# Deferred per-head work in the value and query projection loops: queue depth, issue point and the buffers that hold the convolution result

A Trainium2 kernel in Tile, reviewed for correctness before it was run.

## The reference

~~~python
import math
import jax, jax.numpy as jnp
from jax import lax
import numpy as np
D_MODEL = 1024
BATCH = 1
SEQ = 512
DEPTH = 1
N_META = 16
GDN_HEADS = 8
GDN_DK = 128
GDN_DV = 128
CONV_WIDTH = 4
CHUNK = 64
ATT_HEADS = 8
ATT_KV_HEADS = 2
ATT_HD = 128
ATT_GROUP = ATT_HEADS // ATT_KV_HEADS
IDX_HEADS = 8
IDX_HD = 64
TOPK_MAX = 256
Q_BLOCK = 128
ROPE_THETA = 10000.0
D_FF = 4 * D_MODEL
EPS = 1e-6
GDN_QK_W = GDN_HEADS * GDN_DK
GDN_V_W = GDN_HEADS * GDN_DV
ATT_Q_W = ATT_HEADS * ATT_HD
ATT_KV_W = ATT_KV_HEADS * ATT_HD
SPLITS = (GDN_QK_W, GDN_QK_W, GDN_V_W, GDN_V_W, GDN_HEADS, GDN_HEADS,
          ATT_Q_W, ATT_KV_W, ATT_KV_W, IDX_HEADS * IDX_HD, IDX_HD, IDX_HEADS,
          D_MODEL, D_MODEL)
N_IN = sum(SPLITS)
kernel_name = "hybrid_gdn_dsa_gated_block"
def _rmsnorm(x, g):
    xf = x.astype(jnp.float32)
    y = xf * lax.rsqrt(jnp.mean(xf * xf, axis=-1, keepdims=True) + EPS)
    return (y * g.astype(jnp.float32)).astype(x.dtype)
def _l2norm(x):
    return x * lax.rsqrt(jnp.sum(x * x, axis=-1, keepdims=True) + EPS)
def _rope_tables(pos, dim):
    inv = ROPE_THETA ** (-jnp.arange(0, dim, 2, dtype=jnp.float32) / dim)
    ang = pos.astype(jnp.float32)[:, None] * inv[None, :]
    return jnp.cos(ang), jnp.sin(ang)
def _apply_rope(x, cos, sin):
    half = x.shape[-1] // 2
    xf = x.astype(jnp.float32)
    x1, x2 = xf[..., :half], xf[..., half:]
    c = cos[None, :, None, :]
    s = sin[None, :, None, :]
    return jnp.concatenate([x1 * c - x2 * s, x2 * c + x1 * s], axis=-1).astype(x.dtype)
def _causal_conv(x, w):
    K = w.shape[0]
    T = x.shape[1]
    xp = jnp.pad(x, ((0, 0), (K - 1, 0), (0, 0)))
    y = xp[:, 0:T] * w[0]
    for j in range(1, K):
        y = y + xp[:, j:j + T] * w[j]
    return y
def _gated_delta_rule(q, k, v, beta, g):
    B_, T_, H, dk = q.shape
    dv = v.shape[-1]
    C = CHUNK
    pad = (-N_META) % C
    tail = (-(T_ + pad)) % C
    def padf(a):
        return jnp.pad(a, [(0, 0), (pad, tail)] + [(0, 0)] * (a.ndim - 2))
    q, k, v, beta, g = padf(q), padf(k), padf(v), padf(beta), padf(g)
    N = (T_ + pad + tail) // C
    def vec_chunks(a):
        return a.reshape(B_, N, C, H, a.shape[-1]).transpose(0, 3, 1, 2, 4)
    def sc_chunks(a):
        return a.reshape(B_, N, C, H).transpose(0, 3, 1, 2)
    q, k, v = vec_chunks(q), vec_chunks(k), vec_chunks(v)
    beta, g = sc_chunks(beta), sc_chunks(g)
    gc = jnp.cumsum(g, axis=-1)
    tri_incl = jnp.tril(jnp.ones((C, C), dtype=bool))
    tri_strict = jnp.tril(jnp.ones((C, C), dtype=bool), -1)
    decay = jnp.exp(jnp.where(tri_incl, gc[..., :, None] - gc[..., None, :], -jnp.inf))
    kb = k * beta[..., None]
    A = jnp.where(tri_strict, jnp.einsum('bhncd,bhnsd->bhncs', kb, k) * decay, 0.0)
    eye = jnp.eye(C, dtype=jnp.float32)
    Tm = lax.linalg.triangular_solve(A + eye, jnp.broadcast_to(eye, A.shape),
                                     left_side=True, lower=True, unit_diagonal=True)
    u = jnp.einsum('bhncs,bhnse->bhnce', Tm, v * beta[..., None])
    w = jnp.einsum('bhncs,bhnsd->bhncd', Tm, kb * jnp.exp(gc)[..., None])
    attn = jnp.einsum('bhncd,bhnsd->bhncs', q, k) * decay
    q_dec = q * jnp.exp(gc)[..., None]
    k_tail = k * jnp.exp(gc[..., -1:] - gc)[..., None]
    g_last = jnp.exp(gc[..., -1])
    def to_scan(a):
        return jnp.moveaxis(a, 2, 0)
    xs = (to_scan(q_dec), to_scan(attn), to_scan(u), to_scan(w), to_scan(k_tail), to_scan(g_last))
    def step(S, inp):
        qe, at, u_i, w_i, kt, gl = inp
        v_new = u_i - jnp.einsum('bhcd,bhde->bhce', w_i, S)
        o = jnp.einsum('bhcd,bhde->bhce', qe, S) + jnp.einsum('bhcs,bhse->bhce', at, v_new)
        S = S * gl[..., None, None] + jnp.einsum('bhcd,bhce->bhde', kt, v_new)
        return S, o
    S0 = jnp.zeros((B_, H, dk, dv), jnp.float32)
    _, o = lax.scan(step, S0, xs)
    o = o.transpose(1, 0, 3, 2, 4).reshape(B_, N * C, H, dv)
    return o[:, pad:pad + T_]
def _gdn_branch(q, k, v, z, b_raw, a_raw, conv_w, a_log, dt_bias, norm_w):
    B_, T_, _ = q.shape
    dt = q.dtype
    qkv = jax.nn.silu(_causal_conv(jnp.concatenate([q, k, v], axis=-1), conv_w))
    q, k, v = jnp.split(qkv, [GDN_QK_W, 2 * GDN_QK_W], axis=-1)
    q = q.reshape(B_, T_, GDN_HEADS, GDN_DK).astype(jnp.float32)
    k = k.reshape(B_, T_, GDN_HEADS, GDN_DK).astype(jnp.float32)
    v = v.reshape(B_, T_, GDN_HEADS, GDN_DV).astype(jnp.float32)
    q = _l2norm(q) * (GDN_DK ** -0.5)
    k = _l2norm(k)
    beta = jax.nn.sigmoid(b_raw.astype(jnp.float32))
    g = -jnp.exp(a_log.astype(jnp.float32)) * jax.nn.softplus(a_raw.astype(jnp.float32) + dt_bias.astype(jnp.float32))
    o = _gated_delta_rule(q, k, v, beta, g)
    zf = z.reshape(B_, T_, GDN_HEADS, GDN_DV).astype(jnp.float32)
    o = _rmsnorm(o, norm_w) * jax.nn.silu(zf)
    return o.reshape(B_, T_, GDN_V_W).astype(dt)
def _dsa_branch(q, k, v, qi, ki, wi, rope_att, rope_idx, n_visible):
    B_, T_, _ = q.shape
    cos_a, sin_a = rope_att
    cos_i, sin_i = rope_idx
    q = _apply_rope(q.reshape(B_, T_, ATT_HEADS, ATT_HD), cos_a, sin_a)
    k = _apply_rope(k.reshape(B_, T_, ATT_KV_HEADS, ATT_HD), cos_a, sin_a)
    v = v.reshape(B_, T_, ATT_KV_HEADS, ATT_HD)
    qi = _apply_rope(qi.reshape(B_, T_, IDX_HEADS, IDX_HD), cos_i, sin_i)
    ki = _apply_rope(ki.reshape(B_, T_, 1, IDX_HD), cos_i, sin_i)[:, :, 0]
    wi = wi * ((IDX_HEADS * IDX_HD) ** -0.5)
    kv = jnp.concatenate([k, v], axis=-1)
    topk = min(TOPK_MAX, n_visible // 4)
    nb = -(-T_ // Q_BLOCK)
    Tq = nb * Q_BLOCK
    def to_blocks(a):
        a = jnp.pad(a, [(0, 0), (0, Tq - T_)] + [(0, 0)] * (a.ndim - 2))
        return jnp.moveaxis(a.reshape((B_, nb, Q_BLOCK) + a.shape[2:]), 1, 0)
    key_pos = jnp.arange(T_, dtype=jnp.int32)
    def block(args):
        qb, qib, wib, posb = args
        s = jnp.einsum('bqhd,bsd->bqhs', qib, ki)
        s = jnp.einsum('bqhs,bqh->bqs', jax.nn.relu(s), wib).astype(jnp.float32)
        s = jnp.where(key_pos[None, None, :] <= posb[None, :, None], s, -jnp.inf)
        _, idx = lax.top_k(s, topk)
        kv_sel = jax.vmap(lambda a, i: a[i])(kv, idx)
        k_sel, v_sel = jnp.split(kv_sel, 2, axis=-1)
        qg = qb.reshape(B_, Q_BLOCK, ATT_KV_HEADS, ATT_GROUP, ATT_HD)
        logits = jnp.einsum('bqgrd,bqkgd->bqgrk', qg, k_sel).astype(jnp.float32) * (ATT_HD ** -0.5)
        valid = (idx <= posb[None, :, None])[:, :, None, None, :]
        p = jax.nn.softmax(jnp.where(valid, logits, -jnp.inf), axis=-1).astype(v.dtype)
        o = jnp.einsum('bqgrk,bqkgd->bqgrd', p, v_sel)
        return o.reshape(B_, Q_BLOCK, ATT_Q_W)
    pos_blocks = jnp.arange(Tq, dtype=jnp.int32).reshape(nb, Q_BLOCK)
    out = lax.map(block, (to_blocks(q), to_blocks(qi), to_blocks(wi), pos_blocks))
    return jnp.moveaxis(out, 0, 1).reshape(B_, Tq, ATT_Q_W)[:, :T_]
def setup_inputs(seed: int = 0) -> dict:
    key = jax.random.key(seed)
    ks = jax.random.split(key, 20)
    f32 = jnp.float32
    def nrm(k, shape, scale):
        return jax.random.normal(k, shape, f32) * scale
    def gain(k, shape):
        return 1.0 + 0.02 * jax.random.normal(k, shape, f32)
    dt = jnp.exp(jax.random.uniform(ks[5], (DEPTH, GDN_HEADS), f32, math.log(1e-3), math.log(1e-1)))
    return {
        "x": jax.random.normal(ks[0], (BATCH, SEQ, D_MODEL), f32),
        "meta_tokens": nrm(ks[1], (N_META, D_MODEL), 1.0),
        "pre_mix_norm": gain(ks[2], (DEPTH, D_MODEL)),
        "w_in": nrm(ks[3], (DEPTH, D_MODEL, N_IN), D_MODEL ** -0.5),
        "conv_w": nrm(ks[4], (DEPTH, CONV_WIDTH, 2 * GDN_QK_W + GDN_V_W), CONV_WIDTH ** -0.5),
        "a_log": jnp.log(jax.random.uniform(ks[6], (DEPTH, GDN_HEADS), f32, 1.0, 16.0)),
        "dt_bias": jnp.log(jnp.expm1(dt)),
        "gdn_norm": gain(ks[7], (DEPTH, GDN_DV)),
        "w_branch_gdn": nrm(ks[8], (DEPTH, GDN_V_W, D_MODEL), GDN_V_W ** -0.5),
        "w_branch_dsa": nrm(ks[9], (DEPTH, ATT_Q_W, D_MODEL), ATT_Q_W ** -0.5),
        "w_out": nrm(ks[10], (DEPTH, D_MODEL, D_MODEL), D_MODEL ** -0.5),
        "post_mix_norm": gain(ks[11], (DEPTH, D_MODEL)),
        "pre_mlp_norm": gain(ks[12], (DEPTH, D_MODEL)),
        "w_up": nrm(ks[13], (DEPTH, D_MODEL, D_FF), D_MODEL ** -0.5),
        "w_down": nrm(ks[14], (DEPTH, D_FF, D_MODEL), D_FF ** -0.5),
        "post_mlp_norm": gain(ks[15], (DEPTH, D_MODEL)),
    }
def reference(x, meta_tokens, pre_mix_norm, w_in, conv_w, a_log, dt_bias, gdn_norm,
              w_branch_gdn, w_branch_dsa, w_out, post_mix_norm, pre_mlp_norm, w_up, w_down,
              post_mlp_norm):
    B_, L, _ = x.shape
    meta = jnp.broadcast_to(meta_tokens.astype(x.dtype)[None], (B_, N_META, D_MODEL))
    h = jnp.concatenate([meta, x], axis=1)
    T_ = h.shape[1]
    pos = jnp.arange(T_, dtype=jnp.int32)
    rope_att = _rope_tables(pos, ATT_HD)
    rope_idx = _rope_tables(pos, IDX_HD)
    split_at = [int(i) for i in np.cumsum(SPLITS)[:-1]]
    for l in range(DEPTH):
        n = _rmsnorm(h, pre_mix_norm[l])
        proj = jnp.einsum('btd,dn->btn', n, w_in[l])
        (gq, gk, gv, gz, gb, ga, aq, ak, av, iq, ik, iw, gate_a, gate_b) = jnp.split(proj, split_at, axis=-1)
        y_gdn = _gdn_branch(gq, gk, gv, gz, gb, ga, conv_w[l], a_log[l], dt_bias[l], gdn_norm[l])
        y_dsa = _dsa_branch(aq, ak, av, iq, ik, iw, rope_att, rope_idx, L)
        merged = (jax.nn.sigmoid(gate_a) * jnp.einsum('btv,vd->btd', y_gdn, w_branch_gdn[l])
                  + jax.nn.sigmoid(gate_b) * jnp.einsum('btv,vd->btd', y_dsa, w_branch_dsa[l]))
        mix = jnp.einsum('btd,de->bte', merged, w_out[l])
        h = h + _rmsnorm(mix, post_mix_norm[l])
        n2 = _rmsnorm(h, pre_mlp_norm[l])
        u = jnp.square(jax.nn.relu(jnp.einsum('btd,df->btf', n2, w_up[l])))
        h = h + _rmsnorm(jnp.einsum('btf,fd->btd', u, w_down[l]), post_mlp_norm[l])
    return h[:, N_META:]
_drawn_inputs = setup_inputs
def setup_inputs(seed=0):
    import zlib
    import numpy as np
    out = dict(_drawn_inputs(seed))
    spreads = {}
    factors = {'gdn_norm': 3.797, 'post_mix_norm': 3.79, 'pre_mlp_norm': 13.824, 'post_mlp_norm': 17.705}
    for name, (base, spread) in spreads.items():
        noise = np.random.default_rng([zlib.crc32(name.encode()), seed]).standard_normal(out[name].shape)
        drawn = base * np.exp(spread * noise) if base else spread * noise
        out[name] = __import__('jax').numpy.asarray(drawn.astype(out[name].dtype))
    for name, factor in factors.items():
        out[name] = (out[name] * factor).astype(out[name].dtype)
    return out
~~~

## The kernel before

This version passed the check below.

Parts that the change does not touch are left out, as marked.

~~~python
import math
from contextlib import ExitStack
import numpy as np
import concourse.bass as bass
import concourse.tile as tile
from concourse import mybir
from concourse._compat import with_exitstack
F32 = mybir.dt.float32
F32R = mybir.dt.float32r
I32 = mybir.dt.int32
AF = mybir.ActivationFunctionType
ALU = mybir.AluOpType
AX = mybir.AxisListType
PSUM = bass.MemoryType.PSUM
DRAM = bass.MemoryType.DRAM
P = 128
D = 1024
KT = D // P
NM = 16
L = 512
T = NM + L
HT = T // 2
NH = 8
NT = L // P
DFF = 4096
EPS = 1e-6
BIG = 1e30
TOPK = 128
IDX_H = 8
IDX_D = 64
S4 = {"a": 4 * T, "b": 4 * L}
@with_exitstack
def hybrid_block(ctx: ExitStack, tc: tile.TileContext, io: dict):
    nc = tc.nc
    V, S, G, TE = nc.vector, nc.scalar, nc.gpsimd, nc.tensor
    def pool(name, bufs=1, stack=ctx, **kw):
        return stack.enter_context(tc.tile_pool(name=name, bufs=bufs, **kw))
# ... lines 38 to 49 left out
    def ptile(name, p=None):
        return (p or pp).tile([P, 512], F32, tag="ps", name=name)
    def stile(name):
        return ptile(name, sp)
    def const(name, shape, dt=F32, tag=None):
        return cst.tile(shape, dt, tag=tag or name, name=name)
# ... lines 56 to 58 left out
    tri1 = wk.tile([P, 2, P], F32, tag="tb", name="tri1", bufs=2)
# ... lines 60 to 73 left out
    def wload(src, n, name, room=None):
        raw = wp.tile([P, 1024], F32, tag="raw", name=f"raw_{name}", bufs=2)
        nc.sync.dma_start(raw[:, :n], src)
        if room is None:
            room = [wp.tile([P, 1024], F32R, tag="hl", name=f"{x}_{name}", bufs=5) for x in ("hi", "lo")]
        hi, lo = room
        S.copy(hi[:, :n], raw[:, :n])
        V.tensor_tensor(lo[:, :n], raw[:, :n], f(hi[:, :n]), ALU.subtract)
        return hi, lo
    def rsqrt(out, a, shape, tag):
        p, n = shape
        y, t, h = (wk.tile([P, 40], F32, tag=f"rs_{x}", name=f"{x}_{tag}")[:p, :n] for x in "yth")
# ... lines 86 to 99 left out
    nhi = npool.tile([P, KT, T], F32R, name="nhi")
    nlo = npool.tile([P, KT, T], F32R, name="nlo")
    rb = const("rb", [P, T])
    sqs = wk.tile([P, T], F32, tag="ca", name="sqs", bufs=2)
    xr = slots.tile([P, KT, T], F32, tag="s1", name="xr")
    sq = [slots.tile([P, 4096], F32, tag=("s5", "s6")[x], name=f"sq{x}")[:, : 4 * T].rearrange("p (k t) -> p k t", t=T) for x in range(2)]
    for k in range(KT):
# ... lines 107 to 111 left out
        if k in (0, 2, 4):
            G.tensor_tensor(sq[k // 4][:, k % 4, :], xr[:, k, :], xr[:, k, :], ALU.mult)
        else:
            S.activation(sq[k // 4][:, k % 4, :], xr[:, k, :], AF.Square)
        if k:
            V.tensor_tensor(sqs, sqs if k > 1 else sq[0][:, 0, :], sq[k // 4][:, k % 4, :], ALU.add)
    def token_scales():
        ssn = stile("ssn")
# ... lines 120 to 128 left out
        def rows():
            pb, pc = stile("pb"), stile("pc")
            for t in range(5):
                c, n = tokcols(t)
                dg = wk.tile([P, P], F32, tag="cb", name=f"dg{t}", bufs=2)
# ... lines 134 to 141 left out
    marks, todo = [], []
    def later(keep=0, part=None):
        while len(todo) > keep:
            if part is None:
# ... lines 146 to 149 left out
    def proj_a(w, name, moving=None, m=P, full=True, first=0):
# ... lines 151 to 153 left out
        n2 = (T - first) // 2
        parts = [(ptile(f"pa_{name}_{i}"), first + i * n2, n2) for i in range(2)] if full else [(ptile(f"pa_{name}"), 0, L)]
        for pt, c, n in parts:
            for k in range(KT):
                ws, ms = slice(k * m, (k + 1) * m), slice(base + c, base + c + n)
# ... lines 159 to 161 left out
                if k == KT - 1:
                    marks.append(mark)
        return parts
    misc = const("misc", [96, T])
    G.memset(misc[64:96, :], 0.0)
# ... lines 167 to 175 left out
    rn, scale_rows = token_scales()
    rn3 = rn.rearrange("p (a o) -> p a o", o=1)
    V.tensor_tensor(sc[:, 1:5, :], scp[:, 0:128].rearrange("p (a b) -> p a b", b=32), rn3[:, 1:5].to_broadcast([P, 4, 32]), ALU.mult)
    V.tensor_scalar(sc[:NM, 0, :], scp[:NM, 128:160], rn[:NM, 0:1], None, ALU.mult)
    scale_rows()
    def small(name, n=5):
        return const(name, [P, n, NH])
    beta, gg, t1, t2, t3 = (small(x) for x in ("beta", "gg", "t1", "t2", "t3"))
    S.activation(t1, sc[:, :, 0:8], AF.Tanh, scale=0.5)
    V.tensor_scalar(beta, t1, 1.0, 0.5, ALU.add, ALU.mult)
    V.tensor_tensor(gg, sc[:, :, 8:16], dtb.rearrange("p (o h) -> p o h", o=1).to_broadcast([P, 5, NH]), ALU.add)
    negabs(t1, gg)
    S.activation(t1, t1, AF.Exp)
    V.tensor_scalar(t2, t1, 2.0, None, ALU.add)
    V.reciprocal(t2, t2)
    V.tensor_tensor(t1, t1, t2, ALU.mult)
    V.tensor_tensor(t2, t1, t1, ALU.mult)
    V.tensor_scalar(t3, t2, 1.0 / 17, None, ALU.mult)
    for d in (15, 13, 11, 9, 7, 5, 3):
        V.scalar_tensor_tensor(t3, t3, 1.0 / d, t2, ALU.add, ALU.mult)
    V.scalar_tensor_tensor(t3, t3, 1.0, t1, ALU.add, ALU.mult)
    V.tensor_scalar(gg, gg, 0.0, None, ALU.max)
    V.scalar_tensor_tensor(gg, t3, 2.0, gg, ALU.mult, ALU.add)
    ea = const("ea", [P, NH])
    S.activation(ea, alog, AF.Exp)
    V.scalar_tensor_tensor(gg, gg, -1.0, ea.rearrange("p (o h) -> p o h", o=1).to_broadcast([P, 5, NH]), ALU.mult, ALU.mult)
    gcp = stile("gcp")
    g4 = gg[:, 1:5, :].rearrange("p a b -> p (a b)")
    TE.matmul(gcp[:, 8:40], tri, g4, start=True, stop=True)
    TE.matmul(gcp[:NM, 0:8], tri[:NM, :NM], gg[:NM, 0, :], start=True, stop=True)
    TE.matmul(gcp[:, 48:80], ones, g4, start=True, stop=True)
    TE.matmul(gcp[:NM, 40:48], ones[:NM, :NM], gg[:NM, 0, :], start=True, stop=True)
    gc, gl = small("gc"), small("gl")
    for dst, o in ((gc, 0), (gl, 40)):
        G.memset(dst[:, 0, :], 0.0)
        V.tensor_copy(dst[:, 1:5, :], gcp[:, o + 8 : o + 40])
        V.tensor_copy(dst[:NM, 0, :], gcp[:NM, o : o + 8])
    egc, egl, kts = small("egc"), small("egl"), small("kts")
    S.activation(egc, gc, AF.Exp)
    S.activation(egl, gl, AF.Exp)
    V.tensor_tensor(kts, gl, gc, ALU.subtract)
    last_exp = S.activation(kts, kts, AF.Exp)
    gtp = stile("gtp")
    TE.transpose(gtp[:32, 0:P], gc[:, 1:5, :].rearrange("p a b -> p (a b)"), ident)
    TE.transpose(gtp[:NH, P : P + NM], gc[:NM, 0, :], ident[:NM, :NM])
    gts = wk.tile([32, P + NM], F32, tag="cb", name="gts", bufs=2)
    V.tensor_copy(gts[:, 0:P], gtp[:32, 0:P])
    V.tensor_copy(gts[:NH, P : P + NM], gtp[:NH, P : P + NM])
    gcd = dr.tile([32, P], F32, name="gcd")
    gcdm = dr.tile([NH, NM], F32, name="gcdm")
    G.dma_start(gcd, gts[:, 0:P])
    G.dma_start(gcdm, gts[:NH, P : P + NM])
    E = slots.tile([P, 32, P], F32, tag="s2", name="E")
    for h in range(NH):
        G.dma_start(E[:, 4 * h : 4 * h + 4, :], gcd.rearrange("(o j h) c -> h o j c", o=1, h=NH)[h].broadcast_to([P, NT, P]))
    zsp = cst.tile([P, 1024], F32, tag="st", name="zsp", bufs=2)[:NM]
    Em, Lmm = (zsp[:, o : o + P].rearrange("p (h s) -> p h s", s=NM) for o in (768, 896))
    G.dma_start(Em, gcdm.rearrange("(o a) b -> o a b", o=1).broadcast_to([NM, NH, NM]))
    def decay_abs_lead():
        V.tensor_tensor(Em, Em, gc[:NM, 0, :].rearrange("p (h o) -> p h o", o=1).to_broadcast([NM, NH, NM]), ALU.subtract)
        negabs(Em, Em)
    def decay_abs(h):
        e = E[:, 4 * h : 4 * h + 4, :]
        V.tensor_tensor(e, e, gc[:, 1:5, h : h + 1].to_broadcast([P, NT, P]), ALU.subtract)
        negabs(e, e)
    silu = []
    def conv(g, c0, parts_of, out, name, wide=False):
        if wide:
            both = wk.tile([P, 2, T], F32, tag="tb", name=f"cb_{name}", bufs=2)
            cv, y = both[:, 0, :], both[:, 1, : T - c0]
        else:
            cv = wk.tile([P, T], F32, tag="cv", name=f"cv_{name}", bufs=2)
            y = wk.tile([P, T], F32, tag="y", name=f"cy_{name}", bufs=2)[:, : T - c0]
        for pt, c, n in parts_of:
            S.copy(cv[:, c : c + n], pt[:, :n])
        f0 = parts_of[0][1]
        V.tensor_tensor(cv[:, f0:], cv[:, f0:], rb[:, f0:], ALU.mult)
        S.activation(y, cv[:, c0:], AF.Copy, scale=convw[:, g, 3:4])
        for s in range(1, 4):
            o = max(c0, s)
            V.scalar_tensor_tensor(y[:, o - c0 :], cv[:, o - s : T - s], convw[:, g, 3 - s : 4 - s], y[:, o - c0 :], ALU.mult, ALU.add)
        with tc.issue_after(last_exp.ins):
            silu.append(S.activation(y if out is None else out, y, AF.Silu))
        return y
    kT = slots.tile([P, NH, T], F32, tag="s1", name="kT")
    ssk = const("ssk", [P, 2, 5, 4])
    G.memset(ssk[:, :, 0, :], 1.0)
    rk = const("rk", [P, 2, 5, 4])
    a1, a2, a3 = (small(x) for x in ("a1", "a2", "a3"))
    LD = 4 * (32 * P + 32)
    ld = [dr.tile([16, LD], F32, name=f"ld{x}") for x in range(2)]
    lam = slots.tile([P, 4096], F32, tag="s6", name="lam")
    lhs = slots.tile([P, 32, P], F32, tag="s3", name="lhs")
    lt = lam[:, 0:1024].rearrange("p (r s) -> p r s", s=32)
    XL = lam[:, 1024:3072].rearrange("p (i c) -> p i c", c=64)
    L1 = lam[:, 3072:4096].rearrange("p (i c) -> p i c", c=32)
    def keys(h):
        w = wload(io["w_k"][h], 1024, f"k{h}")
        parts = proj_a(w, f"k{h}")
        later(1, 0)
        conv(8 + h, 0, parts, kT[:, h, :], f"k{h}", wide=h % 4 > 1)
        todo.append(lambda: key_products(h))
    def diagonals(out, a, n):
        d = wk.tile([P, 512], F32, tag="cc", name="diag", bufs=2)[:n, : 4 * n].rearrange("p (a b) -> p a b", b=n)
        V.tensor_tensor(d, a, ident[:n, :n].rearrange("p (o b) -> p o b", o=1).to_broadcast([n, 4, n]), ALU.mult)
        V.tensor_reduce(out, d, AX.X, ALU.add)
    def key_products(h):
        x = h // 4
        gp = stile(f"gp{h}")
        for j in range(NT):
            kt = kT[:, h, NM + j * P : NM + (j + 1) * P]
            TE.matmul(gp[:, j * P : (j + 1) * P], kt, kt, start=True, stop=True)
        g = lhs[:, 4 * h : 4 * h + 4, :]
        S.copy(g, gp.rearrange("p (a b) -> p a b", b=P))
        diagonals(ssk[:, x, 1:5, h % 4], g, P)
        if h % 4 == 3:
            gpm = stile(f"gpm{x}")
            for i in range(4):
                k = kT[:, h - 3 + i, 0:NM]
                TE.matmul(gpm[:NM, i * NM : (i + 1) * NM], k, k, start=True, stop=True)
            g = Lmm[:, h - 3 : h + 1, :]
            S.copy(g, gpm[:NM, : 4 * NM].rearrange("p (a b) -> p a b", b=NM))
            diagonals(ssk[:NM, x, 0, :], g, NM)
    def products(x):
        nonlocal last_exp
        h0 = 4 * x
        if x == 0:
            with tc.issue_after(silu[-1].ins):
                for h in range(NH):
                    e = E[:, 4 * h : 4 * h + 4, :]
                    last_exp = S.activation(e, e, AF.Exp)
                last_exp = S.activation(Em, Em, AF.Exp)
        hh = slice(h0, h0 + 4)
        V.tensor_scalar(ssk[:, x], ssk[:, x], EPS, None, ALU.add)
        rsqrt(rk[:, x].rearrange("p a b -> p (a b)"), ssk[:, x].rearrange("p a b -> p (a b)"), (P, 20), f"k{x}")
        V.tensor_tensor(a2[:, :, hh], rk[:, x], beta[:, :, hh], ALU.mult)
        V.tensor_tensor(a1[:, :, hh], a2[:, :, hh], rk[:, x], ALU.mult)
        V.scalar_tensor_tensor(a3[:, :, hh], a1[:, :, hh], -1.0, egc[:, :, hh], ALU.mult, ALU.mult)
        for h in range(h0, h0 + 4):
# ... lines 315 to 318 left out
        G.dma_start(ld[x][:, : P * P].rearrange("i (c s) -> c i s", s=P), lhs[:, ii, :])
        rd = G.dma_start(lt[64 * x : 64 * x + 64], ld[x].rearrange("i (b q) -> (i b) q", b=4)[:, : 32 * P].rearrange("p (r c) -> p r c", c=P)[:, :, 0:32])
        with tc.issue_after(rd.ins):
            for q in range(2):
                r1, r2 = slice(64 * q, 64 * q + 32), slice(64 * q + 32, 64 * q + 64)
                G.tensor_copy(L1[r2, ii, :], lhs[r2, ii, r1])
            G.tensor_copy(XL[64:128, ii, :], lhs[64:128, ii, 0:64])
    for h in range(NH):
        keys(h)
        if h > 3:
            with tc.issue_after(silu[h - 1].ins):
                decay_abs(2 * h - 8)
                decay_abs(2 * h - 7)
                if h == NH - 1:
                    decay_abs_lead()
    products(0)
    def products_lead():
        for h in range(NH):
            V.scalar_tensor_tensor(Lmm[:, h, :], Lmm[:, h, :], a1[:NM, 0, h : h + 1], Em[:, h, :], ALU.mult, ALU.mult)
    xd = dr.tile([32, 4, 32, 32], F32, name="xd")
    yd = dr.tile([32, 4, 32, 32], F32, name="yd")
    lm_ = dr.tile([NH, NM, NM], F32, name="lm_")
    ym_ = dr.tile([NH, NM, NM], F32, name="ym_")
    def substitute(nlane, n, lt, x, tmp):
        G.memset(x, 0.0)
        G.memset(x.rearrange("p a b -> p (a b)")[:, 0 : n * n : n + 1], 1.0)
        for s in range(n - 1):
            a, b = n - 1 - s, s + 1
            tv = tmp[:, : a * b].rearrange("p (a b) -> p a b", b=b)
            V.tensor_tensor(tv, lt[:, s + 1 :, s : s + 1].to_broadcast([nlane, a, b]), x[:, s : s + 1, :b].to_broadcast([nlane, a, b]), ALU.mult)
            V.tensor_tensor(x[:, s + 1 :, :b], x[:, s + 1 :, :b], tv, ALU.subtract)
            yield
        V.tensor_copy(tmp.rearrange("p (a b) -> p a b", b=n), x.rearrange("p a b -> p b a"))
    Ym = const("Ym", [NM, NH, NM])
    Y = [slots.tile([P, S4[x]], F32, tag=f"s4{x}", name=f"Y{x}")[:, :2048].rearrange("p (i c) -> p i c", c=P) for x in "ab"]
    def inverse():
        lx, ltmp = (wk.tile([P, 1024], F32, tag="tb", name=f"sub{x}", bufs=2) for x in range(2))
        xl = lx.rearrange("p (a b) -> p a b", b=32)
        for x in range(2):
            G.memset(Y[x], 0.0)
        G.memset(XL[0:32, :, 32:64], 0.0)
        yield from substitute(P, 32, lt, xl, ltmp)
        G.dma_start(yd.rearrange("i b r s -> (i b) (r s)"), ltmp)
        G.dma_start(xd.rearrange("i b r s -> (i b) (r s)"), lx)
        for b in (2, 0, 1, 3):
            r = slice(32 * b, 32 * b + 32)
            for x in range(2):
                G.dma_start(Y[x][r, :, r], yd[16 * x : 16 * x + 16, b].rearrange("i s c -> s i c"))
            if b < 3:
                G.dma_start((XL[r, :, r] if b < 2 else L1[r]), xd[:, b].rearrange("i r s -> r i s"))
        yield
        zl, zx = (zsp[:NH, o : o + 256].rearrange("p (a b) -> p a b", b=NM) for o in (0, 256))
        G.dma_start(zl, lm_)
        zt = zsp[:NH, 512:768]
        yield from substitute(NH, NM, zl, zx, zt)
        G.dma_start(ym_.rearrange("h s c -> h (s c)"), zt)
        G.dma_start(Ym, ym_.rearrange("h s c -> s h c"))
    inv = inverse()
    def advance(n):
        for _ in range(n):
            next(inv, None)
    vb = slots.tile([P, 32, P], F32, tag="s5", name="vb")
    vbm = cst.tile([NM, NH, P], F32, tag="st", name="vbm", bufs=2)
    for h in range(NH):
        w = wload(io["w_v"][h], 1024, f"v{h}")
        parts = proj_a(w, f"v{h}")
        later(1, 1)
        vT = conv(16 + h, 0, parts, None, f"v{h}")
        if h == 1:
            products(1)
            products_lead()
            G.dma_start(lm_.rearrange("h r s -> r h s"), Lmm)
            G.affine_select(E, E, pattern=[[0, 32], [1, P]], compare_op=ALU.is_ge, fill=0.0, base=0, channel_multiplier=-1)
        advance(3 if h > 3 else 0)
        def value_rows(h=h, vT=vT):
            ps, pm = stile(f"vtp{h}"), stile(f"vtm{h}")
            for j in range(NT):
                TE.transpose(ps[:, j * P : (j + 1) * P], vT[:, NM + j * P : NM + (j + 1) * P], ident)
            TE.transpose(pm[:NM, 0:P], vT[:, 0:NM], ident)
            for j in range(NT):
                S.mul(vb[:, 4 * h + j, :], ps[:, j * P : (j + 1) * P], a2[:, 1 + j, h : h + 1])
            S.mul(vbm[:, h, :], pm[:NM, 0:P], a2[:NM, 0, h : h + 1])
        todo.append(value_rows)
    qT = slots.tile([P, NH, L], F32, tag="s3", name="qT")
    ssq = const("ssq", [P, NT, NH])
    for h in range(NH):
        w = wload(io["w_q"][h], 1024, f"q{h}")
        q = qT[:, h, :]
        parts = proj_a(w, f"q{h}", first=NM - 4)
        later(1, 1)
        sq = conv(h, NM, parts, q, f"q{h}")
        S.activation(sq, q, AF.Square)
        def scores(h=h, q=q, sq=sq):
            ps = stile(f"qss{h}")
            for j in range(NT):
                TE.matmul(ps[:, j : j + 1], sq[:, j * P : (j + 1) * P], one, start=True, stop=True)
            S.copy(ssq[:, :, h], ps[:, 0:NT])
            pa = stile(f"qk{h}")
            for j in range(NT):
                c = j * P
                TE.matmul(pa[:, c : c + P], kT[:, h, NM + c : NM + c + P], q[:, c : c + P], start=True, stop=True)
            e = E[:, 4 * h : 4 * h + 4, :]
            V.tensor_tensor(e, pa.rearrange("p (j c) -> p j c", c=P), e, ALU.mult)
        todo.append(scores)
        advance(5)
    later()
    rq, rqq = small("rq", NT), small("rqq", NT)
    advance(60)
    V.tensor_scalar(ssq, ssq, EPS, None, ALU.add)
    rsqrt(rq.rearrange("p a b -> p (a b)"), ssq.rearrange("p a b -> p (a b)"), (P, 32), "q")
    V.tensor_scalar(rq, rq, float(P) ** -0.5, None, ALU.mult)
    V.scalar_tensor_tensor(rqq, rq, 1.0 / P, rq, ALU.mult, ALU.mult)
    def rows_part(pt, pairs, lhs, t, cs, first=True, last=True):
        for i, (c, (hi, lo)) in enumerate(pairs):
            for kk in range(2):
                lh, ll = lhs(2 * c + kk, t)
                whi, wlo = (a.rearrange("p (k d) -> p k d", k=2)[:, kk, cs] for a in (hi, lo))
                beg, end = first and i + kk == 0, last and i == len(pairs) - 1 and kk == 1
                TE.matmul(pt, lh, whi, start=beg, stop=False)
                TE.matmul(pt, lh, wlo, start=False, stop=False)
                TE.matmul(pt, ll, whi, start=False, stop=end)
    def proj_half(src, name, lhs, evac, chunks=4, room=lambda: None, order=range(NT)):
        pts = [stile(f"{name}{t}") for t in range(4)]
        for c in range(chunks):
            w = wload(src[c], 1024, f"{name}{c}", room())
            for t in order:
                rows_part(pts[t], [(c, w)], lhs, t, slice(0, 512), c == 0, c == chunks - 1)
        for t in order:
            evac(pts[t], t)
    def proj_rows(src, name, lhs, evac, done, more, room):
        proj_half(src[0], f"{name}a", lhs, lambda pt, t: evac(pt, t, 0, 512, 0))
        ws = [(c, wload(src[1, c], 1024, f"{name}b{c}", room[c])) for c in range(4)]
        for t in range(NT):
            pt = ptile(f"{name}b{t}")
            rows_part(pt, ws, lhs, t, slice(0, 512))
            evac(pt, t, 512, 512, 1)
            done(t, 2)
            if t:
                more(t - 1)
        more(NT - 1)
    gnh = const("gnh", [P, P])
    G.dma_start(gnh, io["gdn_norm"].broadcast_to([P, P]))
    zn = slots.tile([P, NT, D], F32, tag="s6", name="zn")
    def z_products():
        for hf in range(4):
            ws = [wload(io["w_z"][hf, c], 1024, f"z{hf}{c}") for c in range(2)]
            for t in range(NT):
                pt = ptile(f"pb_z{hf}{t}")[:, :256]
                ts = slice(NM + t * P, NM + (t + 1) * P)
                for k in range(KT):
                    whi, wlo = (a[:, (k % 4) * 256 : (k % 4) * 256 + 256] for a in ws[k // 4])
                    TE.matmul(pt, nhi[:, k, ts], whi, start=(k == 0), stop=False)
                    TE.matmul(pt, nhi[:, k, ts], wlo, start=False, stop=False)
                    mm = TE.matmul(pt, nlo[:, k, ts], whi, start=False, stop=(k == KT - 1))
                    if k % (KT // 2) == KT // 2 - 1 and k < KT - 1:
                        yield mm
                zg = wk.tile([P, T], F32, tag=("y", "cv")[t % 2], name=f"zg{hf}{t}", bufs=2)[:, :256]
# ... lines 476 to 490 left out
    Mt = wk.tile([P, 1024], F32, tag="tb", name="Mt", bufs=2)
# ... lines 492 to 514 left out
    for qd in range(4):
        pm, py = stile(f"pm2{qd}"), stile(f"py2{qd}")
        M2 = wk.tile([64, 512], F32, tag="tb", name=f"M2{qd}", bufs=2)
# ... lines 518 to 529 left out
    def ktok(cols, n, col, h0, name):
# ... lines 531 to 533 left out
        kt = wk.tile([P, 512], F32, tag="cc", name=f"kt{name}", bufs=2)[:n].rearrange("p (a b) -> p a b", b=P)
# ... lines 535 to 538 left out
    def recurrence():
        st = cst.tile([P, NH, P], F32, tag="st", name="st_m", bufs=2)
        grp = (0, 4)
        kt = [ktok(slice(0, NM), NM, 0, h0, f"m{h0}") for h0 in grp]
        for a, h0 in enumerate(grp):
# ... lines 544 to 546 left out
            wsb = wk.tile([P, 512], F32, tag="cb", name=f"wm{h0}", bufs=2)[:NM]
# ... lines 548 to 551 left out
        for j in range(NT):
            last = j == NT - 1
            c = slice(NM + j * P, NM + (j + 1) * P)
            st2 = None if last else cst.tile([P, NH, P], F32, tag="st", name=f"st_{j}", bufs=2)
            sso = wk.tile([P, NH], F32, tag="sso", name=f"sso{j}", bufs=2)
            osb = wk.tile([P, NH, P], F32, tag="tb", name=f"osb{j}", bufs=2)
# ... lines 558 to 562 left out
            for h0 in grp:
                R[h0] = wk.tile([P, 512], F32, tag="ca", name=f"R{j}{h0}", bufs=2)
# ... lines 565 to 567 left out
            for h0 in grp:
# ... lines 569 to 571 left out
                wsb[h0] = wk.tile([P, 512], F32, tag="cb", name=f"w{j}{h0}", bufs=2)
# ... lines 573 to 588 left out
            for h0 in grp:
# ... lines 590 to 593 left out
                V.tensor_tensor(o, po, o, ALU.add)
                sq = R[h0]
                S.activation(sq, o, AF.Square)
                V.tensor_reduce(sso[:, h0 : h0 + 4], sq.rearrange("p (a b) -> p a b", b=P), AX.X, ALU.add)
            st = st2
            V.tensor_tensor(sso, sso, rqq[:, j, :], ALU.mult)
            V.tensor_scalar(sso, sso, EPS, None, ALU.add)
            ro = wk.tile([P, NH], F32, tag="ro", name=f"ro{j}", bufs=2)
# ... lines 602 to 611 left out
    def rope_tables(name):
        tb = wk.tile([P, 2, T], F32, tag="tb", name=f"tb_{name}", bufs=2)
# ... lines 614 to 617 left out
    def rope(parts, tb, half, base, out, name, np_=P):
        for pt, c, n in parts:
            u = wk.tile([P, T], F32, tag="y", name=f"ru_{name}{c}", bufs=2)
# ... lines 621 to 629 left out
    ik = cst.tile([P, 2, T], F32R, tag="st", name="ik", bufs=2)
    ikr = wk.tile([P, T], F32, tag="cv", name="ikr", bufs=2)
# ... lines 632 to 636 left out
    iq = slots.tile([P, 8, L], F32R, tag="s1", name="iq")
    def index_queries(m):
        w = wload(io["w_iq"][m], 1024, f"iq{m}")
        r = wk.tile([P, T], F32, tag="cv", name=f"iqr{m}", bufs=2)[:, :L]
# ... lines 641 to 649 left out
    ak = slots.tile([P, S4["a"]], F32R, tag="s4a", name="ak").rearrange("p (x g t) -> p x g t", x=2, g=2)
    mask = slots.tile([P, S4["b"]], F32, tag="s4b", name="mask")[:, : sum(nks)]
    def index_scores(i):
        nk = nks[i]
        parts = [(0, nk)] if nk <= 512 else [(0, nk // 2), (nk // 2, nk // 2)]
        acc = mask[:, offs[i] : offs[i] + nk]
        for h in range(IDX_H):
            qs = slice(i * P, (i + 1) * P)
            r = wk.tile([P, T], F32, tag="ca", name=f"ir{i}{h}", bufs=2)[:, :nk]
            for o, n in parts:
                ps = stile(f"is{i}{h}{o}")
                TE.matmul(ps[:, :n], iq[:, h, qs], ik[:, 0, o : o + n], start=True, stop=False)
# ... lines 662 to 674 left out
    yhi = slots.tile([P, NH, L], F32R, tag="s3", name="yhi")
    ylo = slots.tile([P, NH, L], F32R, tag="s2", name="ylo")
    mg = slots.tile([P, KT, L], F32, tag="s5", name="mg")
# ... lines 678 to 693 left out
    av = [cst.tile([P, 5, 256], F32R, tag="st", name=f"av{x}", bufs=2) for x in range(2)]
    V.memset(misc, 0.0)
    S.copy(av[0][0:96, 4, :], misc[:, 0:256])
    for g in range(2):
        w = wload(io["w_ak"][g], 1024, f"ak{g}")
        r = wk.tile([P, T], F32, tag="cv", name=f"akr{g}", bufs=2)
        rope(proj_a(w, f"ak{g}"), tba, 64, 0, r, f"ak{g}")
        split(ak[:, 0, g, :], ak[:, 1, g, :], r)
    for g in range(2):
        w = wload(io["w_av"][g], 1024, f"av{g}")
        vT = wk.tile([P, T], F32, tag="cv", name=f"avT{g}", bufs=2)
        for pt, c, n in proj_a(w, f"av{g}"):
            V.tensor_tensor(vT[:, c : c + n], pt[:, :n], rb[:, c : c + n], ALU.mult)
        ps, pm = stile(f"avp{g}"), stile(f"avm{g}")
        for t in range(4):
            TE.transpose(ps[:, t * P : (t + 1) * P], vT[:, NM + t * P : NM + (t + 1) * P], ident)
        TE.transpose(pm[:NM, 0:P], vT[:, 0:NM], ident)
        gs = slice(g * P, (g + 1) * P)
        split(av[0][:, 0:4, gs], av[1][:, 0:4, gs], ps.rearrange("p (a b) -> p a b", b=P))
# ... lines 713 to 716 left out
    def queries(g, r_):
        if r_ == 0:
            aq.append(slots.tile([P, 2, 4, L], F32R, tag=("s6", "s3")[g], name=f"aq{g}"))
        w = wload(io["w_aq"][4 * g + r_], 1024, f"aq{g}{r_}")
        query_done(g, r_, proj_a(w, f"aq{g}{r_}", full=False))
    def query_done(g, r_, parts):
        a = aq[g]
        r = wk.tile([P, T], F32, tag="cv", name=f"aqr{g}{r_}", bufs=2)[:, :L]
        rope(parts, tba, 64, NM, r, f"aq{g}{r_}")
        split(a[:, 0, r_, :], a[:, 1, r_, :], r)
    for r_ in range(4):
        queries(0, r_)
    for i in range(NT):
        nk = nks[i]
        mk = mask[:, offs[i] : offs[i] + nk]
        m8 = wk.tile([P, 8], F32, tag="m8", name=f"m8{i}", bufs=2)
        if i == 0:
            rev = wk.tile([P, 512], F32, tag="cc", name="rev", bufs=2)[:, :nk]
# ... lines 735 to 747 left out
    lms = slots.tile([P, 2, 4, T], F32, tag="s1", name="lms")
    scale = float(P) ** -0.5
    pm3 = [wk.tile([P, 512], F32R, tag="cc", name=f"pm3{x}", bufs=2)[0:96, :] for x in range(2)]
    for x in range(2):
        S.copy(pm3[x], misc[:, 0:512])
    sgb = slots.tile([P, KT, L], F32, tag="s2", name="sgb")
    aq.append(slots.tile([P, 2, 4, L], F32R, tag="s3", name="aq1"))
# ... lines 755 to 779 left out
    def softmax(g, i):
        nk = nks[i]
        parts = [(0, nk)] if nk <= 512 else [(0, nk // 2), (nk // 2, nk // 2)]
        qs = slice(i * P, (i + 1) * P)
        a = aq[g]
        lm = lms[:, i % 2, :, :nk]
        mx = wk.tile([P, 3, 4], F32, tag="mx", name=f"mx{i}{g}", bufs=2)
        for r_ in range(4):
            with after_piece():
                init = -3.0e38
                for pi, (o, n) in enumerate(parts):
                    ps = stile(f"as{i}{g}{r_}{o}")
                    TE.matmul(ps[:, :n], a[:, 0, r_, qs], ak[:, 0, g, o : o + n], start=True, stop=False)
# ... lines 793 to 802 left out
        nm, sm, rs = (wk.tile([P, 4], F32, tag=x, name=f"{x}{i}{g}", bufs=2) for x in ("nm", "sm", "rs"))
        V.tensor_scalar(nm, mx[:, len(parts) - 1, :], -scale, None, ALU.mult)
        for r_ in range(4):
            S.activation(lm[:, r_, :], lm[:, r_, :], AF.Exp, bias=nm[:, r_ : r_ + 1], scale=scale, accum_out=sm[:, r_ : r_ + 1])
# ... lines 807 to 818 left out
    def values(g, i, lm):
# ... lines 820 to 823 left out
        for t in range(i + 2):
# ... lines 825 to 838 left out
            else:
                ph = wk.tile([P, 512], F32R, tag="ca", name=f"ph{i}{g}{t}", bufs=2)
                pl = wk.tile([P, 512], F32R, tag="cb", name=f"pl{i}{g}{t}", bufs=2)
# ... lines 842 to 862 left out
    mhi = slots.tile([P, KT, L], F32R, tag="s1", name="mhi")
    mlo_ = [slots.tile([P, S4[x]], F32R, tag=f"s4{x}", name=f"mlo{x}")[:, :2048].rearrange("p (k t) -> p k t", t=L) for x in "ab"]
    mlo = [mlo_[k // 4][:, k % 4, :] for k in range(KT)]
    for m in range(KT):
# ... lines 867 to 875 left out
        tm = wk.tile([P, T], F32, tag="y", name=f"tm{m}", bufs=2)[:, :L]
# ... lines 877 to 879 left out
    h2 = slots.tile([P, NT, D], F32, tag="s3", name="h2")
    gx = slots.tile([P, 4, D], F32, tag="s5", name="gx")
# ... lines 882 to 887 left out
    xs = slots.tile([P, NT, D], F32, tag="s6", name="xs")
# ... lines 889 to 891 left out
    def rms(out, a, t, sc_, name):
        v = wk.tile([P, 1], F32, tag="rv", name=f"rv_{name}", bufs=2)
# ... lines 894 to 898 left out
    def root(out, v, name):
        y, t, h = (wk.tile([P, 1], F32, tag=f"rt_{x}", name=f"{x}_{name}", bufs=2) for x in "yth")
# ... lines 901 to 905 left out
    def mix_done(t, n):
        r1 = wk.tile([P, 1], F32, tag="r1", name=f"r1{t}", bufs=2)
# ... lines 908 to 912 left out
    bop = {x: mp.tile([P, 2, 4, 256], F32R, name=f"bop{x}") for x in ("B11", "B21", "B22", "T1")}
    F = [cst.tile([P, 1024], F32, tag="st", name=f"F0{x}", bufs=2) for x in range(2)] + [wk.tile([P, 1024], F32, tag="tb", name=f"F1{x}", bufs=2) for x in range(2)]
    def fblock(b, t):
        return F[2 * b + t // 2][:, 512 * (t % 2) : 512 * (t % 2) + 512].rearrange("p (k t) -> p k t", t=P)
    def operand(x, t_, src):
        nonlocal last_n2
        if x == "B12" and x not in bop:
            t = slots.tile([P, 2, 2, 4, 256], F32R, tag="s1", name="b12t2")
# ... lines 921 to 934 left out
    def token_sums():
# ... lines 936 to 945 left out
        t4 = [cst.tile([P, 1024], F32R, tag="st", name=f"t4{x}", bufs=2) for x in range(2)]
# ... lines 947 to 951 left out
    def mlp_scale():
        sm = wk.tile([P, NT], F32, tag="s1", name="s1n", bufs=2)
# ... lines 954 to 959 left out
    def o_evac(pt, t, c0, n, i):
        cs = slice(c0, c0 + n)
        V.tensor_tensor(h2[:, t, cs], pt, gpost[:, cs], ALU.mult)
        jk = wk.tile([P, T], F32, tag="ca", name=f"jk{i}{t}", bufs=2)[:, :n]
# ... lines 964 to 966 left out
    room = quarters_of(slots.tile([P, 4, 1024], F32R, tag="s2", name="oroom"))
    proj_rows(io["w_out"], "o", lambda k, t: (mhi[:, k, t * P : (t + 1) * P], mlo[k][:, t * P : (t + 1) * P]), o_evac, mix_done, mix_more,
              (room[0:2], room[2:4], None, None))
    gfin = [wk.tile([P, 512], F32, tag="cc", name=f"gfin{x}", bufs=2) for x in range(2)]
    for x in range(2):
        G.dma_start(gfin[x], io["post_mlp_norm"][:, 512 * x : 512 * x + 512].broadcast_to([P, 512]))
    acc_ = [slots.tile([P, S4[x]], F32, tag=f"s4{x}", name=f"macc{x}")[:, :2048].rearrange("p (t d) -> p t d", d=D) for x in "ab"]
    acc = [acc_[t // 2][:, t % 2, :] for t in range(NT)]
    ss3 = const("ss3", [P, NT, 4])
    NG = DFF // 512
# ... lines 977 to 979 left out
    def pair(name):
# ... lines 981 to 985 left out
        hi = wp.tile([P, 1024], F32R, tag="hl", name=f"hi_{name}", bufs=5)
        return [hi, side["lo"] if x == 2 and "lo" in side else wp.tile([P, 1024], F32R, tag="hl", name=f"lo_{name}", bufs=5)]
    def up_block(i, k, g):
        return io["w_up"][4 * g + 2 * i : 4 * g + 2 * i + 2, :, 512 * k : 512 * k + 512].rearrange("m p c -> p m c")
    def load(raw, i, k, g):
        nc.sync.dma_start(raw.rearrange("p (m c) -> p m c", m=2), up_block(i, k, g))
    def parts(raw, room):
        split(room[0], room[1], raw)
        return room
    def product(pt, w, b, start):
        b = [x.rearrange("p (k t) -> p k t", t=256) for x in b] if isinstance(b, list) else [b[:, 0], b[:, 1]]
# ... lines 997 to 1002 left out
    def copied(pt, tag, name):
        t = wk.tile([P, T], F32, tag=tag, name=name, bufs=2)[:, :L]
        S.copy(t, pt)
        return t
    def hidden(g, i, j, a, b=None):
        u = wk.tile([P, T], F32, tag="y", name=f"u{g}{i}{j}", bufs=2)[:, :L]
# ... lines 1009 to 1016 left out
    def up_plain(g):
        early = quarters_of(slots.tile([P, 4, 1024], F32R, tag="s2", name="eroom"))
        ws = [wload(io["w_up"][4 * g + m], 1024, f"up{g}{m}", (early[0:2], early[2:4], None, None)[m]) for m in range(4)]
        us[g] = slots.tile([P, 2, 4, L], F32R, tag="s6", name=f"u{g}")
# ... lines 1021 to 1032 left out
    def up(g):
        nm = f"up{g}"
        if g == 1:
            R = {"21": gx[:, 2, :], "22": gx[:, 3, :]}
            for x in ("11", "12"):
                R[x] = wp.tile([P, 1024], F32, tag="raw", name=f"raw_{nm}{x}", bufs=2)
        else:
            R = {x: side["R"][:, i, :] for i, x in enumerate(("11", "12", "21", "22"))}
        if "S" not in side:
            side["S"] = wk.tile([P, 1024], F32, tag="tb", name="Ssum", bufs=2)
            side["lo"] = wk.tile([P, 1024], F32R, tag="tb", name="lo_side", bufs=2)
# ... lines 1044 to 1046 left out
        X = ptile(f"{nm}X")
        product(X, parts(R["11"], pair(f"{nm}A11")), bop["B11"], True)
        E1 = copied(X, "cb", f"E1{g}")
        us[g] = slots.tile([P, 2, 4, L], F32R, tag="s2", name=f"u{g}")
        V.tensor_tensor(s_, R["21"], R["22"], ALU.add)
        Y = ptile(f"{nm}Y")
        product(Y, parts(s_, pair(f"{nm}S1")), bop["T1"], True)
        E5 = copied(Y, "ca", f"E5{g}")
        V.tensor_tensor(s_, s_, R["11"], ALU.subtract)
        product(X, parts(s_, pair(f"{nm}S2")), bop["T2"], False)
        U = copied(X, "cv", f"U{g}")
        V.tensor_tensor(s_, R["12"], s_, ALU.subtract)
        product(Y, parts(s_, pair(f"{nm}S4")), bop["B22"], False)
        hidden(g, 0, 1, U, Y)
        V.tensor_tensor(R["21"], R["11"], R["21"], ALU.subtract)
        product(X, parts(R["21"], pair(f"{nm}S3")), bop["T3"], False)
        hidden(g, 1, 1, E5, X)
        Z = ptile(f"{nm}Z")
        product(Z, parts(R["12"], pair(f"{nm}A12")), bop["B21"], True)
        hidden(g, 0, 0, E1, Z)
        product(X, parts(R["22"], pair(f"{nm}A22")), bop["T4"], False)
        hidden(g, 1, 0, X)
    def lhs(gs):
# ... lines 1070 to 1072 left out
    def down(gs):
# ... lines 1074 to 1080 left out
        for hf in range(2):
            c0 = 2 * (gs[0] % 2)
            n = 2 * len(gs)
            proj_half(io["w_down"][g // 2][hf][c0 : c0 + n], f"d{g}{hf}", lhs(gs), lambda pt, t: evac(pt, t, hf), n, lambda: pair("d"), (2, 3, 0, 1))
    def down_last(g):
        def d_evac(pt, t, c0, n, i, end):
            a = acc[t][:, c0 : c0 + n]
            V.tensor_tensor(a, a, pt, ALU.add)
            jk = wk.tile([P, T], F32, tag="ca", name=f"jd{i}{t}", bufs=2)[:, :n]
            if end:
                V.tensor_tensor_reduce(out=jk, in0=a, in1=a, scale=1.0, scalar=0.0, op0=ALU.mult, op1=ALU.add, accum_out=ss3[:, t, i : i + 1])
            else:
                S.activation(jk, a, AF.Square, accum_out=ss3[:, t, i : i + 1])
            G.tensor_tensor(a, a, gfin[c0 // 512][:, c0 % 512 : c0 % 512 + n], ALU.mult)
        def out(t, n):
            r3 = wk.tile([P, 1], F32, tag="r1", name=f"r3{t}", bufs=2)
# ... lines 1097 to 1120 left out
    side["pair"] = quarters_of(slots.tile([P, 4, 1024], F32R, tag="s5", name="side_pair"))[0:2]
    turn = 3
    side["R"] = slots.tile([P, 4, 1024], F32, tag="s6", name="R")
# ... lines 1124 to 1131 left out
def layout(x, meta_tokens, pre_mix_norm, w_in, conv_w, a_log, dt_bias, gdn_norm, w_branch_gdn, w_branch_dsa, w_out,
           post_mix_norm, pre_mlp_norm, w_up, w_down, post_mlp_norm):
    def cols(w, c0, n, width=P):
        k = w.shape[0] // P
        a = np.asarray(w)[:, c0 : c0 + n * width].reshape(k, P, n, width)
        return a.transpose(2, 1, 0, 3).reshape(n, P, k * width)
    w = np.asarray(w_in)[0]
# ... lines 1139 to 1154 left out
    def table(dim):
# ... lines 1156 to 1160 left out
        return np.stack([np.tile(np.concatenate([c, c]), (r, 1)), np.tile(np.concatenate([-s, s]), (r, 1))], axis=1).astype(np.float32)
# ... lines 1162 to 1171 left out
OUT = "out"
def kernel(**inputs):
# ... lines 1174 to 1177 left out
    io = {k: nc.dram_tensor(k, a.shape, mybir.dt.from_np(a.dtype), kind="ExternalInput").ap() for k, a in arrays.items()}
    io[OUT] = nc.dram_tensor(OUT, (L, D), F32, kind="ExternalOutput").ap()
# ... lines 1180 to 1184 left out
~~~

## The change

The per-head follow-up work of the value and query loops (the value transposes, and the query norms and score products) is deferred by one more head, and is issued behind the first half of the current projection instead of the second. TensorE then has the convolution result ready well before it needs it, and does not wait for the vector chain. Since one more convolution result is alive at a time, odd heads take their result from the `ca` work buffers and even heads keep `y`, so each tag still needs only two slots.

~~~diff
--- before.py
+++ after.py
@@ -238,15 +238,15 @@
         e = E[:, 4 * h : 4 * h + 4, :]
         V.tensor_tensor(e, e, gc[:, 1:5, h : h + 1].to_broadcast([P, NT, P]), ALU.subtract)
         negabs(e, e)
     silu = []
-    def conv(g, c0, parts_of, out, name, wide=False):
+    def conv(g, c0, parts_of, out, name, wide=False, room="y"):
         if wide:
             both = wk.tile([P, 2, T], F32, tag="tb", name=f"cb_{name}", bufs=2)
             cv, y = both[:, 0, :], both[:, 1, : T - c0]
         else:
             cv = wk.tile([P, T], F32, tag="cv", name=f"cv_{name}", bufs=2)
-            y = wk.tile([P, T], F32, tag="y", name=f"cy_{name}", bufs=2)[:, : T - c0]
+            y = wk.tile([P, T], F32, tag=room, name=f"cy_{name}", bufs=2)[:, : T - c0]
         for pt, c, n in parts_of:
             S.copy(cv[:, c : c + n], pt[:, :n])
         f0 = parts_of[0][1]
         V.tensor_tensor(cv[:, f0:], cv[:, f0:], rb[:, f0:], ALU.mult)
@@ -381,10 +381,10 @@
     vbm = cst.tile([NM, NH, P], F32, tag="st", name="vbm", bufs=2)
     for h in range(NH):
         w = wload(io["w_v"][h], 1024, f"v{h}")
         parts = proj_a(w, f"v{h}")
-        later(1, 1)
-        vT = conv(16 + h, 0, parts, None, f"v{h}")
+        later(2, 0)
+        vT = conv(16 + h, 0, parts, None, f"v{h}", room=("y", "ca")[h % 2])
         if h == 1:
             products(1)
             products_lead()
             G.dma_start(lm_.rearrange("h r s -> r h s"), Lmm)
@@ -404,10 +404,10 @@
     for h in range(NH):
         w = wload(io["w_q"][h], 1024, f"q{h}")
         q = qT[:, h, :]
         parts = proj_a(w, f"q{h}", first=NM - 4)
-        later(1, 1)
-        sq = conv(h, NM, parts, q, f"q{h}")
+        later(2, 0)
+        sq = conv(h, NM, parts, q, f"q{h}", room=("y", "ca")[h % 2])
         S.activation(sq, q, AF.Square)
         def scores(h=h, q=q, sq=sq):
             ps = stile(f"qss{h}")
             for j in range(NT):
~~~

## The check

The check is the build for the chip, then a run in the instruction-level simulator with its race detector on. The run must end, and the outputs must be finite and agree with the reference within bounds. The ways it can end:

A. it passes
B. a data race: two accesses to the same memory (SBUF, PSUM or DRAM) that nothing orders, a PSUM bank conflict among them
C. a semaphore race: a wait that different increments can meet, or an increment or clear that is not ordered with a wait and can change what the wait sees
D. deadlock or hang: instructions wait on each other for ever, whether the build finds the cycle, the simulator stops, or the run times out
E. NaN or inf turns up in an output or on the way
F. wrong values: finite, but they differ from the reference by more than the check allows
G. a read of memory that was never written or still holds another tile's data, or an access out of bounds
H. the build refuses the kernel: no space, an operand or instruction that the hardware rules do not allow, or a check of the builder such as low-precision accumulation
I. the chip stops the program with an error

## The review, before the run

**Slots for the longer life of `vT` and `sq`.** After `later(2, 0)` two closures stay queued while `conv` takes a third result.
- Value loop: at h=2 the queue keeps [v0, v1] and v2 goes to `y`, which holds v0 and v2. At h=3 v0 is popped and v3 goes to `ca` beside v1. At h=4 v1 is popped and v4 takes v0's slot. Two buffers per tag suffice.
- Handover: the value loop ends with [v5, v6, v7]. q0 pops v5 and takes v4's `y` slot. q1 pops v6 and takes v5's `ca` slot. q2 pops v7 and takes v6's slot. No slot cycle.
- `ca` already holds a `[P, T]` fp32 tile (`sqs`), so there is no growth. The next `ca` user, `R` in `recurrence`, comes after `later()` has drained the queue.

**Issue point.** Part 0 only moves NoSync edges to an earlier matmul of the current projection. The popped closures depend on convolutions at least two heads back. PSUM tiles are allocated inside the closures, so none is held across the longer delay. No cycle is visible.

**Query side.** `scores` needs `E` after `affine_select`, which is traced at v1. `ssq` is read after `later()`. Both are safe.

**Queue contents on entry to the value loop.** This place deserves the least trust, because `todo` is shared with the key loop and `keys` still uses `later(1, 0)`.
- keys(0) leaves [k0] and keys(1) leaves [k0, k1]. From keys(2) on, one is popped and one appended, so keys(7) leaves [k6, k7].
- Before the change: v0 popped k6 and left [k7, v0]. v1 popped k7, and then `if h == 1: products(1)` ran with all eight `key_products` traced.
- After the change: at v0 the length is 2, so `while len(todo) > keep` pops nothing and the queue becomes [k6, k7, v0]. At v1 the length is 3, so only k6 is popped. `products(1)` and `products_lead()` are then traced with `key_products(7)` still queued. It is popped at v2.

`products(0)` is unaffected, since k0..k5 have run by then. No visible line drains the queue in between.

**What `products(1)` reads.** `key_products(7)` is the only writer of three regions, the meta norms apart, which the memset also writes:
- `ssk[:, 1, 1:5, 3]`, through `diagonals(ssk[:, x, 1:5, h % 4], g, P)`. The early memset covers only `ssk[:, :, 0, :]`.
- `lhs[:, 28:32, :]`, through `S.copy(g, gp...)`. `lhs` is the first visible tile in `s3`.
- `Lmm[:, 4:8, :]` and the meta norms `ssk[:NM, 1, 0, :]`, in the `h % 4 == 3` branch.

The first bad instruction is `V.tensor_scalar(ssk[:, x], ssk[:, x], EPS, None, ALU.add)` with x=1. It reads all 20 columns, and the four token-tile columns of head 7 were never written.

Tile orders accesses as traced. It cannot create a dependency on a write that is traced later, and would instead treat `key_products(7)` as a write after these reads. The build has no slot reason to object, because these tiles already have other writes. The race detector sees an ordered write-after-read.

The simulator holds NaN in those bytes. If the read itself is not reported, NaN goes through `rsqrt` into `rk`, `a2`, `a1` and `a3`. `lhs` for head 7 and `Lmm` for heads 4..7 are also read unwritten, so the triangular inverses become NaN and the output follows. Finite wrong values are unlikely: only the meta norms have a finite stand-in, the 1.0 from the memset.

**Remedy.** Drain the key closures before `products(1)`, for example with `later(1, 0)` while h < 2, or move `products(1)` to h == 2.

The choice between G and E depends on whether the check reports the unwritten read itself or the NaN that it carries.

A 3%, B 1%, C 1%, D 2%, E 37%, F 3%, G 51%, H 2%, I 0%.
Forecast: G

## The result

The version read memory that it had not written, or went out of bounds.

~~~text
RuntimeError: Attempt to read data for sbuf tensor ssk_329 (id: 51) accessed memory that's partially uninitialized
~~~

## The repair

A later version passed the same check. Against the failing version:

~~~diff
--- before.py
+++ after.py
@@ -376,19 +376,19 @@
     inv = inverse()
     def advance(n):
         for _ in range(n):
             next(inv, None)
     vb = slots.tile([P, 32, P], F32, tag="s5", name="vb")
     vbm = cst.tile([NM, NH, P], F32, tag="st", name="vbm", bufs=2)
     for h in range(NH):
         w = wload(io["w_v"][h], 1024, f"v{h}")
         parts = proj_a(w, f"v{h}")
-        later(2, 0)
+        later(1 if h < 2 else 2, 0)
         vT = conv(16 + h, 0, parts, None, f"v{h}", room=("y", "ca")[h % 2])
         if h == 1:
             products(1)
             products_lead()
             G.dma_start(lm_.rearrange("h r s -> r h s"), Lmm)
             G.affine_select(E, E, pattern=[[0, 32], [1, P]], compare_op=ALU.is_ge, fill=0.0, base=0, channel_multiplier=-1)
         advance(3 if h > 3 else 0)
         def value_rows(h=h, vT=vT):
             ps, pm = stile(f"vtp{h}"), stile(f"vtm{h}")
~~~

## Why

**The fault.** `todo` is one list shared by the key, value and query loops. Its depth decides when `key_products` is traced, and the change deepened the queue without moving a reader that sits at a fixed trip: `if h == 1: products(1)`.

**The count.** `later(keep)` runs entries `while len(todo) > keep`. Its pop is left out above. First-in-first-out order is assumed here, and the version before and the repair both fit it.
- The key loop uses `later(1, 0)` and then appends. keys(0) leaves [k0], keys(1) leaves [k0, k1], and each later trip runs one entry and adds one. keys(7) leaves [k6, k7].
- Version before, `later(1, 1)`: v0 runs k6 and leaves [k7, v0]. v1 runs k7, then calls `products(1)`. All eight key products are traced.
- Failing version, `later(2, 0)`: v0 finds length 2, runs nothing and leaves [k6, k7, v0]. v1 finds length 3 and runs k6 only. `products(1)` is traced while k7 is still queued, and k7 would run at v2.

**From there to the message.** `ssk` is filled by a memset and by `diagonals`. `G.memset(ssk[:, :, 0, :], 1.0)` covers tile index 0. `diagonals(ssk[:, x, 1:5, h % 4], g, P)` fills one head's column of the token tiles. For x=1, column 3 belongs to head 7, so k7 is its only writer.

`products(1)` opens with `V.tensor_scalar(ssk[:, x], ssk[:, x], EPS, None, ALU.add)`. It reads 20 values per partition, of which `ssk[:, 1, 1:5, 3]`, four values, were never written. That matches "sbuf tensor ssk_329" and "partially uninitialized". Tile tracks dependencies as instructions are traced, so it cannot make this read wait for a write traced later.

**The repair.** The one changed line is `later(1 if h < 2 else 2, 0)` in the value loop. With it, v0 runs k6 and leaves [k7, v0]. v1 runs k7 and leaves [v0], and only then is `products(1)` traced. After v1 the queue is [v0, v1]. The failing version reaches the same [v0, v1] at v2, once k7 has run. From that point on the two queues are alike, so the deeper queue is kept where it was wanted.

This is a cure, because the writes are now traced before their readers. It also restores the order for the other data that k7 produces: `lhs[:, 28:32, :]`, `Lmm[:, 4:8, :]` and `ssk[:NM, 1, 0, :]`. `products(1)` and `products_lead()` read these.

**Not involved.** The repair leaves the `room` argument with the tags `("y", "ca")[h % 2]`, the part argument 0, and `later(2, 0)` in the query loop. That version passes, so none of them is the cause.

**Not settled.** The message names the tensor but no instruction. That the `tensor_scalar` is the reader follows from the code order. The run stopped there, so what the unwritten `lhs` and `Lmm` regions would have done was not run.

## On a chip

Yes, it would do harm on a chip, by the code: the head 7 key norms, the head 7 block of `lhs` and the meta blocks in `Lmm` for heads 4 to 7 would be read before their values exist. Those heads would be computed from whatever bytes lay there, and nothing in the kernel would report it. What those bytes hold on a chip is not shown, and no chip run is shown.

## The review in hindsight

The review named the cause, the tensor in the message and the letter. The deciding step was to work out the queue on entry to the value loop, "keys(7) leaves [k6, k7]", and then to replay v0 and v1 with keep 2 against the fixed trip of `products(1)`. That step found that "It is popped at v2".

Its next step was to list which regions have `key_products(7)` as their only writer. The early memset covers only `ssk[:, :, 0, :]`, so column 3 of the token tiles had no stand-in. This turned a late closure into an unwritten read rather than a stale one.

The letter was held at 51 against 37 for NaN. The run settles that split: the read of `ssk` was itself refused. The first remedy it offered, `later(1, 0)` while h < 2, is what the repair does. The second, moving `products(1)` to h == 2, is not run. As worded it falls short: `products_lead()`, left at h == 1, would still read `Lmm[:, 4:8, :]` before k7 is traced, so the statements behind it would have to move too.

## What to carry to other kernels

When the depth of a deferred-work queue changes, write out its contents on entry to the loop and after each of the first trips, including entries left by an earlier loop. Then check every statement pinned to a fixed trip number against the closures that produce its inputs. Tile orders accesses in the order they are traced, so a producer still in a Python list gives its reader no dependency, and the reader meets unwritten memory or an older value.
